# A change to a kernel

A Trainium2 kernel in raw Bass. Each change is traced through the code before it is run; then its result is given, and at the end why.

## The inputs

From the reference program:

~~~python
D_MODEL = 1024
BATCH = 1
SEQ = 256
DEPTH = 2
N_MEM = 256
HEAD_DIM = 64
N_MEM_HEADS = 4
MEM_WIDTH = N_MEM_HEADS * HEAD_DIM
CONV_WIDTH = D_MODEL - MEM_WIDTH
CONV_K = 3
N_Q_HEADS = CONV_WIDTH // HEAD_DIM
N_KV_HEADS = 4
GROUP = N_Q_HEADS // N_KV_HEADS
Q_WIDTH = N_Q_HEADS * HEAD_DIM
KV_WIDTH = N_KV_HEADS * HEAD_DIM
A_PROJ = 3 * CONV_WIDTH + MEM_WIDTH
B_PROJ = Q_WIDTH + MEM_WIDTH
WINDOW = 128
BLOCK = 128
REL_BUCKETS = 32
REL_MAX_DIST = 128
D_FF = ((8 * D_MODEL + 3 * 256 - 1) // (3 * 256)) * 256
N_A = DEPTH // 2
N_B = DEPTH - N_A
EPS = 1e-5
N_MIXERS = 2
N_ML_LAYERS = (DEPTH + 1) // 2
N_NSA_LAYERS = DEPTH // 2
RMS_EPS = 1e-6
LN_EPS = 1e-6
NEG_INF = -1e30
ML_INNER = 2 * D_MODEL
ML_HEADS = 4
ML_DH = ML_INNER // ML_HEADS
ML_CONV = 4
ML_QKV_BLK = 4
ML_NBLK = ML_INNER // ML_QKV_BLK
ML_CHUNK = 64
NSA_HEADS = 16
NSA_GROUPS = 4
NSA_HPG = NSA_HEADS // NSA_GROUPS
NSA_DK = 64
NSA_DV = 64
NSA_INNER = NSA_HEADS * NSA_DV
ROPE_DIM = NSA_DK // 4
def setup_inputs(seed=0):
    out = dict(first_inputs(seed))
    for name, value in second_inputs(seed + 1).items():
        if name != "x":
            out[name + "_2"] = value
    return out
def setup_inputs(seed=0):
    import zlib
    import numpy as np
    out = dict(_drawn_inputs(seed))
    spreads = {}
    factors = {'kv_norm': 3.934,
     'b_sinks': 6.75,
     'mem_norm': 7.967,
     'ml_conv_b_2': 3.077,
     'ml_ln_w_2': 5.395,
     'ml_skip_2': 8.0,
     'nsa_norm_2': 8.0,
     'nsa_b_gate_2': 8.0,
     'nsa_cmp_pe_2': 4.659,
     'final_norm_2': 2.957}
    for name, (base, spread) in spreads.items():
        noise = np.random.default_rng([zlib.crc32(name.encode()), seed]).standard_normal(out[name].shape)
        drawn = base * np.exp(spread * noise) if base else spread * noise
        out[name] = __import__('jax').numpy.asarray(drawn.astype(out[name].dtype))
    for name, factor in factors.items():
        out[name] = (out[name] * factor).astype(out[name].dtype)
    return out
~~~

## The kernel

This version passes the check below. Parts that the changes do not touch are left out, as marked.

~~~python
from contextlib import ExitStack
import numpy as np
import concourse.bass as bass
from concourse import mybir
F32 = mybir.dt.float32
F32R = mybir.dt.float32r
ALU = mybir.AluOpType
ACT = mybir.ActivationFunctionType
AX_X = mybir.AxisListType.X
P = 128
T = 256
D = 1024
KC = D // P
# ... lines 14 to 18 left out
EPS2 = 1e-6
# ... lines 20 to 25 left out
RING = 6
# ... lines 27 to 39 left out
        self.u, self.n, self.bank, self.free = u, n, bank, free
_units = 0
_chunks = []
def _plan(entries, banks):
    global _units
    out = {}
    for i, e in enumerate(entries):
# ... lines 47 to 50 left out
        bank = banks[len(out) % len(banks)] if isinstance(banks, list) else banks(e)
# ... lines 52 to 74 left out
OUT_ORDER = [("out", k) for k in range(KC)]
# ... lines 76 to 98 left out
PN_OUT = _plan(OUT_ORDER, [])
UNITS = _units
Z_BEFORE = [(4, 5), (6, 8), (9, 10), (11, 14)]
Z_BEHIND = [(5, 6), (8, 9), (10, 11), (14, 14)]
PAIRS = [("mem", 0, c) for c in range(2)] + [("swa", 0, c) for c in range(6)] + [("mem", 1, c) for c in range(2)]
PAIRS_A, PAIRS_B = (0, 2), (2, 10)
Y_A_SLOTS = [0, 1, 2, 3, 4, 6, 5, 7]
Y_FFN0 = 8
Y_B = Y_FFN0 + FG
Y_FFN1 = Y_B + 8
Y_ML = Y_FFN1 + FG
Y_N = Y_ML + ML_CH
Y_OF_PAIR = [Y_A_SLOTS.index(6), Y_A_SLOTS.index(7)] + [Y_B + i for i in range(8)] + [Y_N + i for i in range(8)]
S_ML = 2 * FG
# ... lines 113 to 119 stand in the diff
TURNED_B = (7, 6, 0, 4)
(Q_A, Q_FFN0, Q_KV, Q_FFN1, Q_FINAL1, Q_ML, Q_NSA, Q_FINAL2) = range(8)
ROW_A, ROW_MEM, ROW_F0, ROW_KV, ROW_F1, ROW_ML, ROW_NSA = range(7)
def swa_head(c, h):
    return 6 * (c // 3) + c % 3 + 3 * h
def pair_banks(t):
    return (0, 2) if t < PAIRS_A[1] else (2 * (t % 2), 2 * (t % 2) + 1)
def nsa_head(i):
    c, par = i // 2, i % 2
    return 4 * (2 * (c // 4) + par) + c % 4
def build(nc, xT, x_d, memT, mem_d, stream, cols_d, ident_d, causal_d, bias_d, swamask_d, rope_d, sel_d, bd_d, mlw_d,
          gsel_d, gatew_d, w1_d, w2_d, rows_d, out):
    with ExitStack() as ctx:
# ... lines 133 to 148 left out
        wh = own("wh", [P, RING, 1024], F32R)
        wl = own("wl", [P, RING, 1024], F32R)
        x = own("x", [P, 2, D])
# ... lines 152 to 154 left out
        xjunk = place("xjunk", xsq_at, [P, D])
        xo = place("xo", hxa_at, [P, D])
        grow2 = place("grow2", xsq_at + 4096, [P, D])
# ... lines 158 to 175 left out
        ssq = own("ssq", [P, 8, 2])
# ... lines 177 to 179 left out
        ms = own("ms", [P, 2])
# ... lines 181 to 191 left out
        B = region(16384)
# ... lines 193 to 197 left out
        ajunk = place("ajunk", A, [P, D])
# ... lines 199 to 202 left out
        memx = place("memx", C, [P, 2, D])
# ... lines 204 to 224 left out
        grow1 = place("grow1", C + 12288, [P, D])
        xg = place("xg", C, [P, 2, D])
# ... lines 227 to 262 left out
        w1 = place("w1", B, [P, 2, 16, P])
# ... lines 264 to 289 left out
        ps = ctx.enter_context(nc.psum_tensor("ps", [P, 8, 512], F32))
# ... lines 291 to 301 left out
        wh_ready, wl_ready, unit_done, proj_taken = (
            sem(n) for n in ("wh_ready", "wl_ready", "unit_done", "proj_taken"))
        consts_set, gain2_ready, gw_ready, bias_ready = (
            sem(n) for n in ("consts_set", "gain2_ready", "gw_ready", "bias_ready"))
        x_ready, memx_landed, mssq_ready, mstd_ready, mrt_ready, norms_landed, first_landed, half_hi, half_lo = (
            sem(n) for n in ("x_ready", "memx_landed", "mssq_ready", "mstd_ready", "mrt_ready", "norms_landed",
                             "first_landed", "half_hi", "half_lo"))
        x_turned, ssq_ready, std2_ready, rt2_ready, diag_ready, rrow_made, rrow_ready, x1_ready, out_ready, half_ready, xo_made, last_ready = (
            sem(n) for n in ("x_turned", "ssq_ready", "std2_ready", "rt2_ready", "diag_ready", "rrow_made",
                             "rrow_ready", "x1_ready", "out_ready", "half_ready", "xo_made", "last_ready"))
# ... lines 312 to 314 left out
        silu_ready, prod_ready, yhi_ready, y_ready, acc_done = (
            sem(n) for n in ("silu_ready", "prod_ready", "yhi_ready", "y_ready", "acc_done"))
# ... lines 317 to 369 left out
        def _(sp):
# ... lines 371 to 386 left out
            for u in range(RING, RING + RAW):
                load(u, u)
            sp.dma_start(memx[:], mem_d).then_inc(memx_landed, 16)
            for u in range(RING + RAW, 2 * RING):
                load(u, u)
            turns = PN["kc", 0].u // RING
            with sp.Fori(2, turns) as i:
                for s in range(RING):
                    load(RING * i + s, s)
            def fetch(src, dst, done):
                for h in (0, HD):
                    sp.dma_start(dst[h:h + 8, :], src[h + 8:h + 16, :]).then_inc(done, 16)
                    sp.dma_start(dst[h + 8:h + 16, :], src[h:h + 8, :]).then_inc(done, 16)
            k_at = {PN[e].u + 7: r for r, e in enumerate((("ks", 0), ("ks", 1), ("kw", 0), ("kw", 1), ("q", 0)))}
            q_at = {PN["q", c].u + d: c for c, d in zip(range(1, N_PAIRS), (8, 7, 6, 6, 6, 7, 7))}
            for u in range(RING * turns, UNITS):
# ... lines 403 to 414 left out
            for p in range(3):
                o = (slice(0, 512), slice(512, D), slice(0, 640))[p]
                sp.wait_ge(out_ready, p + 1)
                sp.dma_start(out[:, p // 2, o], x[:, 0, o] if p < 2 else xo[:, o]).then_inc(out_stored, 16)
            sp.wait_ge(out_stored, 64)
        @block.tensor
        def _(pe):
            def weights(u):
                pe.wait_ge(wl_ready, u + 1)
            def three(o, w_s, w_cols, act, hi, lo, start, stop=False):
                pe.matmul(o, wh[:, w_s, w_cols], act[hi], start=start, stop=False, skip_group_check=True)
                pe.matmul(o, wh[:, w_s, w_cols], act[lo], start=False, stop=False, skip_group_check=True)
                return pe.matmul(o, wl[:, w_s, w_cols], act[hi], start=False, stop=stop, skip_group_check=True)
            def project_to(u, s, bank, free, hx, first=None):
                if free is not None:
                    pe.wait_ge(proj_taken, free)
                weights(u)
                project_part(s, bank, hx, 0, KC, first).then_inc(unit_done, 1)
            def project_part(s, bank, hx, k0, k1, first=None):
                for k in range(k0, k1):
                    if first is not None:
                        pe.wait_ge(lo_ready, first + k + 1)
                    mm = three(ps[:, bank, 0:T], s % RING, slice(k * P, k * P + P), hx,
# ... lines 438 to 441 left out
            def project_tokens(c, hx, between=None):
                if c.free:
                    pe.wait_ge(proj_taken, c.free)
                for half in range(2):
                    weights(c.u + half)
                    s = (c.u + half) % RING
                    for kk in range(4):
                        k = 4 * half + kk
                        wc = slice(kk * 256, kk * 256 + 256)
                        for st in range(2):
                            o = ps[:, c.bank, st * T:st * T + T]
                            tok = slice(st * P, st * P + P)
                            pe.matmul(o, hx[:, k, 0, tok], wh[:, s, wc], start=(k == 0 and st == 0), stop=False,
                                      skip_group_check=True)
                            pe.matmul(o, hx[:, k, 1, tok], wh[:, s, wc], start=False, stop=False,
                                      skip_group_check=True)
                            mm = pe.matmul(o, hx[:, k, 0, tok], wl[:, s, wc], start=False, stop=(k == KC - 1),
                                           skip_group_check=True)
                    mm.then_inc(unit_done, 1)
                    if half == 0 and between is not None:
                        between()
            def accumulate(u, s, yk, first, last, order=BY_HALF, done=True):
                weights(u)
                for t, half in order:
                    tok = slice(t * P, t * P + P)
                    o = ps[:, 2 * t + half, :]
                    wc = slice(512 * half, 512 * half + 512)
                    pe.matmul(o, y[:, yk, 0, tok], wh[:, s % RING, wc], start=first, stop=False,
                              skip_group_check=True)
                    pe.matmul(o, y[:, yk, 1, tok], wh[:, s % RING, wc], start=False, stop=False,
                              skip_group_check=True)
                    mm = pe.matmul(o, y[:, yk, 0, tok], wl[:, s % RING, wc], start=False, stop=last,
                                   skip_group_check=True)
                    if last and (t, half) != (1, 1):
                        mm.then_inc(acc_done, 1)
                if done:
                    mm.then_inc(unit_done, 1)
            def turn_x(rnd, banks):
# ... lines 480 to 483 left out
                pe.wait_ge(x_ready, 4 * rnd + 2)
# ... lines 485 to 489 left out
                for t in range(2):
                    pe.wait_ge(x_ready, 4 * rnd + t + 3)
# ... lines 492 to 594 left out
            def both_parts(s, bank, hx, k):
                o, wc = ps[:, bank, :], slice(k * P, k * P + P)
                if k == 0:
                    pe.matmul(o, wh[:, s % RING, wc], hx[:, k, :, :], start=True, stop=False, skip_group_check=True)
                    return pe.matmul(o[:, 0:T], wl[:, s % RING, wc], hx[:, k, 0, :], start=False, stop=False,
                                     skip_group_check=True)
                pe.matmul(o[:, 0:T], wl[:, s % RING, wc], hx[:, k, 0, :], start=False, stop=False,
                          skip_group_check=True)
                return pe.matmul(o, wh[:, s % RING, wc], hx[:, k, :, :], start=False, stop=(k == KC - 1),
                                 skip_group_check=True)
            def ffn(plan, f, rnd, y0, hs, row):
                u0 = plan["gu", 0, 0]
                def gate_up(u, s, j):
# ... lines 608 to 610 left out
                    mm.then_inc(unit_done, 1)
# ... lines 612 to 628 left out
                for k in range(KC):
                    pe.wait_ge(lo_ready, 8 * hs + k + 1)
                    for j in range(2):
                        mm = both_parts(u0 + j, 4 + j, hxa, k)
                        if k == KC - 1:
                            mm.then_inc(unit_done, 1)
# ... lines 635 to 646 left out
            for j, e in enumerate(A_PRE):
# ... lines 648 to 651 left out
                elif j < 2:
# ... lines 653 to 658 left out
                    project_part(PA[e].u, PA[e].bank, hxa, KC // 2, KC, 0 if j == 0 else None).then_inc(unit_done, 1)
                elif e == A_FIRST[-1]:
# ... lines 661 to 664 left out
                    project_part(PA[e].u, PA[e].bank, hxa, KC // 2, KC).then_inc(unit_done, 1)
# ... lines 666 to 783 left out
            def ml_out(a, b):
                for c in range(a, b):
                    pe.wait_ge(y_ready, Y_ML + c + 1)
                    u = PM_OUT["out", c]
                    accumulate(u, u, c % 4, c == 0, c == ML_CH - 1)
            ml_rows(0)
            for h in range(ML_HEADS):
# ... lines 791 to 799 left out
                if h < ML_HEADS - 1:
# ... lines 801 to 807 left out
                    project_part(z.u, z.bank, hxa, 5, KC).then_inc(unit_done, 1)
                else:
# ... lines 810 to 812 left out
                    accumulate(u, u, 0, True, False, [(0, 0), (0, 1)], False)
                    ml_part(h)
                    accumulate(u, u, 0, True, False, [(1, 0), (1, 1)])
                ml_var(h)
            ml_out(1, ML_CH)
            def compress():
                pe.wait_ge(w1_landed, 16)
                pe.wait_ge(blk_ready, 4)
                for t in range(16):
                    for kv in range(2):
                        at = (16 * kv + t) * 4 * NCMP
                        mm = pe.matmul(ps[HD * kv:HD * kv + HD, 1, 0:P], blocks64[:, at:at + HD], w1[:, kv, t, :],
# ... lines 825 to 846 left out
            for j, e in enumerate(N_PRE):
# ... lines 848 to 939 left out
            def n_units(p, k):
                if k == 0 and len(N_FILL[p]) == 1:
                    c = PN[N_FILL[p][0]]
                    pe.wait_ge(proj_taken, c.free)
                    weights(c.u)
                    project_part(c.u % RING, c.bank, hxa, 0, KC // 2)
                    n_turn(2 * p - 1)
                    project_part(c.u % RING, c.bank, hxa, KC // 2, KC).then_inc(unit_done, 1)
                    return
                for e in N_FILL[p][k:k + 1]:
                    project(PN[e], hxa)
            def n_output(a, b):
                for k in range(a, b):
                    if k == 0:
                        pe.wait_ge(n_exp, 2 * N_PAIRS)
                        pe.wait_ge(proj_taken, PN["z", 7].n + 1)
# ... lines 956 to 971 stand in the diff
                    pe.wait_ge(y_ready, Y_N + k + 1)
                    weights(PN_OUT["out", k])
                    for half in range(2):
                        part(0, k, half)
# ... lines 976 to 982 stand in the diff
                    pe.wait_ge(cmp_ready, 2)
                if p >= 1:
                    n_turn(2 * p - 2)
                n_units(p, 0)
                if p == 0:
                    compress_out(1)
                elif len(N_FILL[p]) == 2:
                    n_turn(2 * p - 1)
                n_units(p, 1)
                if p >= 1:
                    n_values(p - 1)
# ... lines 994 to 1001 left out
        def _(act):
            link = Chain(act, act_chain)
            def split(v):
                if v >= RING:
                    act.wait_ge(unit_done, v - RING + 1)
                act.wait_ge(landed[v % RAW], 16 * (v // RAW + 1))
                act.activation(wh[:, v % RING, :], raw[:, v % RAW, :], ACT.Copy).then_inc(wh_ready, 1)
# ... lines 1009 to 1011 left out
            def ahead_in_loop(i, s):
                v = s + AHEAD
                act.wait_ge(unit_done, RING * i + (v - RING + 1))
                act.wait_ge(landed[v % RAW], 32 * i + 16 * (v // RAW + 1))
                act.activation(wh[:, v % RING, :], raw[:, v % RAW, :], ACT.Copy).then_inc(wh_ready, 1)
# ... lines 1017 to 1023 left out
            def square(q, t, junk=xjunk, src=x):
                act.activation(junk[:], src[:, t, :], ACT.Square, accum_out=ssq[:, q, t:t + 1]).then_inc(ssq_ready, 1)
                act.wait_ge(ssq_ready, 2 * q + t + 1)
            def square_sums(q, rnd):
                for t in range(2):
                    act.wait_ge(x_ready, 4 * rnd + 3 + t)
# ... lines 1030 to 1032 left out
            def root2(q, e):
                act.activation(std2[:, q, :], ssq[:, q, :], ACT.Sqrt, bias=eps[:, e:e + 1], scale=1.0 / D)\
                    .then_inc(std2_ready, 1)
            def highs(hx, gain, stage, turned, banks, before=None):
                for k in range(KC):
                    b, h = TURN_AT[k]
                    act.wait_ge(x_turned, 4 * turned + b + 1)
                    if before is not None:
# ... lines 1041 to 1098 left out
            def exps(t):
# ... lines 1100 to 1105 left out
                for h in range(2):
                    for st in range(2):
                        o = slice(st * T, st * T + T) if kind == "mem" else slice(st * P, st * P + P + st * P)
                        j = 2 * h + st
                        e = act.activation(prob[:, b, 512 * h + o.start:512 * h + o.stop], ps[:, banks[h], o], ACT.Exp,
                                           bias=nmax[:, b, j:j + 1], scale=1.0 if kind == "mem" else -1.0,
                                           accum_out=sums[:, b, j:j + 1])
# ... lines 1113 to 1130 left out
            def ffn(plan, f, q, y0, rnd, gain):
                u0 = plan["gu", 0, 0]
                def split_at(v, i):
                    if i is None:
                        split(v)
                        return
                    act.wait_ge(unit_done, 12 * i + (v - RING + 1))
                    act.wait_ge(landed[v % RAW], 64 * i + 16 * (v // RAW + 1))
                    act.activation(wh[:, v % RING, :], raw[:, v % RAW, :], ACT.Copy).then_inc(wh_ready, 1)
                def group(g, i=None):
                    def at(n, per):
                        return n if i is None else per * i + n
                    b = u0 + 6 * g - 2 if g else u0
                    def copy(n):
                        act.wait_ge(unit_done, at(b + 2 * n + 2, 12))
# ... lines 1146 to 1180 left out
            def split_half(u, half):
                o = slice(512 * half, 512 * half + 512)
                act.activation(wh[:, u, o], raw[:, u, o], ACT.Copy).then_inc(wh_ready if half else half_hi, 1)
# ... lines 1184 to 1207 left out
            for j, e in enumerate(A_PRE):
# ... lines 1209 to 1216 left out
                if j == 6:
                    act.wait_ge(memx_landed, 16)
                    for t in range(2):
                        act.activation(memx[:, t, :], memx[:, t, :], ACT.Square, accum_out=mssq[:, t:t + 1])\
                            .then_inc(mssq_ready, 1)
                    act.wait_ge(mssq_ready, 2)
                    act.activation(mstd, mssq, ACT.Sqrt, bias=eps[:, 0:1], scale=1.0 / D).then_inc(mstd_ready, 1)
# ... lines 1224 to 1244 left out
            for c in range(ML_CH + 3):
                if c < ML_CH:
                    if c == 0:
# ... lines 1248 to 1251 left out
                        for t in range(2):
                            e = act.activation(std2[:, Q_ML, t:t + 1], ssq[:, Q_ML, t:t + 1], ACT.Sqrt,
                                               bias=eps[:, 1:2], scale=ms[:, t:t + 1])
# ... lines 1255 to 1267 left out
                if c == 1:
                    ahead(PM["z", Z_EARLY[1]].u)
                    act.wait_ge(rt2_ready, Q_FINAL1 + 1)
# ... lines 1271 to 1274 left out
                if c >= 3:
# ... lines 1276 to 1278 left out
                    if b % 4 == 3:
                        act.wait_ge(v_done, b + 1)
                        for st in range(2):
                            act.activation(mvt[:, st, 512 * (b // 4):512 * (b // 4) + 512], ps[:, (2, 7)[st], :],
                                           ACT.Copy, scale=-1.0 / 512, accum_out=vmean[:, st:st + 1])\
# ... lines 1284 to 1292 left out
            link(act.activation(g_e[:], g_n[:], ACT.Exp))
# ... lines 1294 to 1313 left out
            for h in range(ML_HEADS):
# ... lines 1315 to 1326 left out
                for b in range(2):
                    e = act.activation(h_sq[:, 2 * b:2 * b + 2, :], ps[:, 6 + b, :], ACT.Square)
# ... lines 1329 to 1352 left out
            for j, e in enumerate(N_PRE):
# ... lines 1354 to 1363 left out
            def n_exps(t):
# ... lines 1365 to 1367 left out
                for st in range(2):
                    o = slice(st * P, st * P + P + st * P)
                    for b in range(2):
                        e = act.activation(nprob[:, t % 3, 384 * b + o.start:384 * b + o.stop],
                                           ps[:, 2 * (t % 2) + b, o], ACT.Exp, scale=-1.0,
                                           bias=nmax[:, t % 2, 2 * b + st:2 * b + st + 1],
                                           accum_out=sums2[:, t // 2 % 2, 4 * (t % 2) + 2 * b + st:
# ... lines 1375 to 1436 left out
                        act.activation(n_e[:, e[1] % 2, :], zs[:, e[1], :], ACT.Tanh, scale=0.5).then_inc(z_tanh, 1)
            ahead(PN["z", 6].u)
            n_high(N_PAIRS - 2)
            n_copy(2 * N_PAIRS - 1)
            ahead(PN["z", 7].u)
            ahead(PN_OUT["out", 0])
            n_high(N_PAIRS - 1)
            for k in range(1, KC):
                ahead(PN_OUT["out", k])
            root_table()
            act.wait_ge(x_ready, 4 * 5 + 2)
# ... lines 1448 to 1463 stand in the diff
        @block.vector
        def _(dve):
            link = Chain(dve, dve_chain)
            def low(s, wait):
                dve.wait_ge(wh_ready, wait)
                dve.tensor_tensor(wl[:, s % RING, :], raw[:, s % RAW, :], wh[:, s % RING, :].bitcast(F32),
                                  ALU.subtract).then_inc(wl_ready, 1)
            def ahead(u):
                if u + AHEAD < UNITS:
                    low(u + AHEAD, u + AHEAD + 1)
            def lows(src, hx, gain, stage, k0=0, k1=KC):
# ... lines 1475 to 1486 left out
            def invert2(q):
                dve.wait_ge(std2_ready, q + 1)
                dve.reciprocal(rt2[:, q, :], std2[:, q, :]).then_inc(rt2_ready, 1)
                dve.wait_ge(rt2_ready, q + 1)
# ... lines 1491 to 1494 left out
            def rows(row, bank, dst):
                dve.wait_ge(rrow_made, row + 1)
                dve.tensor_copy(dst[:], ps[:, bank, 0:T]).then_inc(rrow_ready, 1)
                dve.wait_ge(rrow_ready, row + 1)
            def take_from(u, bank, dst, r, scale=None):
                dve.wait_ge(unit_done, u + 1)
                src = ps[:, bank, 0:T]
                if scale is None:
                    dve.tensor_tensor(dst, src, r[:], ALU.mult).then_inc(proj_taken, 1)
                else:
                    dve.scalar_tensor_tensor(out=dst, in0=src, scalar=scale, in1=r[:], op0=ALU.mult,
# ... lines 1506 to 1510 left out
            def take(c, dst, r, scale=None):
                take_from(c.u, c.bank, dst, r, scale)
            def take_tokens(c, dst, r):
                dve.wait_ge(unit_done, c.u + 2)
                for st in range(2):
                    mm = dve.tensor_scalar(dst[:, st, :], ps[:, c.bank, st * T:st * T + T], r[:, st:st + 1],
                                           None, ALU.mult)
                mm.then_inc(proj_taken, 1)
            def residual(rnd, u_last, order=BY_HALF):
                for p, (t, half) in enumerate(order):
                    o = slice(512 * half, 512 * half + 512)
                    if p < 3:
                        dve.wait_ge(acc_done, 3 * rnd + p + 1)
                    else:
                        dve.wait_ge(unit_done, u_last + 1)
                    dve.tensor_tensor(x[:, t, o], x[:, t, o], ps[:, 2 * t + half, :], ALU.add).then_inc(x_ready, 1)
# ... lines 1527 to 1553 left out
            def maxima(t):
# ... lines 1555 to 1563 left out
                for h in range(2):
                    head = swa_head(c, h)
                    for st in range(2):
                        o = slice(st * P, st * P + P + st * P)
                        sa = ps[:, pair_banks(t)[h], o]
                        e = dve.tensor_tensor_reduce(out=sa, in0=sa, in1=biasm[:, head, o], scale=-1.0,
                                                     scalar=nsinks[:, head:head + 1], op0=ALU.add, op1=ALU.min,
                                                     accum_out=nm[:, 2 * h + st:2 * h + st + 1])
                e.then_inc(rowmax_ready, 1)
            def probs(t):
                b = t % 2
                dve.wait_ge(exp_ready, t + 1)
                if PAIRS[t][0] == "swa":
                    link(dve.tensor_tensor(sums[:, b, 0:4], sums[:, b, 0:4], esink[:, b, :], ALU.add))
                link(dve.reciprocal(coef[:, b, 0:4], sums[:, b, 0:4]))
# ... lines 1579 to 1587 left out
            def ffn(plan, f, q, y0, rnd, u_last, gain, stage, row, between, later=None):
                u0 = plan["gu", 0, 0]
                r2 = R[:].unsqueeze(1).to_broadcast([P, 2, T])
                def low_at(v, i):
                    low(v, v + 1 if i is None else 12 * i + (v + 1))
                def group(g, i=None):
                    def at(n, per):
                        return n if i is None else per * i + n
                    b = u0 + 6 * g - 2 if g else u0
                    def add_parts(n, dst):
                        dve.wait_ge(gu_copied, at(2 * FG * f + 2 * g + n + 1, 4))
                        dve.tensor_tensor(dst[:], ps[:, 4 + 2 * n:6 + 2 * n, 0:T], f_c[:, n, :, :], ALU.add)\
# ... lines 1600 to 1640 left out
                if later is not None:
# ... lines 1642 to 1646 left out
            dve.memset(eps[:, 1:2], EPS2)
            dve.memset(cu[:, 0:2], 0.0)
            dve.memset(eps[:, 2:3], 1.0).then_inc(consts_set, 1)
            def low_half(u, half):
                o = slice(512 * half, 512 * half + 512)
                dve.wait_ge(wh_ready if half else half_hi, u + 1)
                dve.tensor_tensor(wl[:, u, o], raw[:, u, o], wh[:, u, o].bitcast(F32), ALU.subtract)\
                    .then_inc(wl_ready if half else half_lo, 1)
# ... lines 1655 to 1667 left out
            def take_a(e):
# ... lines 1669 to 1681 left out
                link(dve.tensor_tensor(cu[:, 2:T + 2], t_u[:], t_c[:], ALU.mult))
                link(dve.tensor_scalar(t_y[:], cu[:, 0:T], col("aconv", j), None, ALU.mult))
                for tap in (1, 2):
                    link(dve.scalar_tensor_tensor(out=t_y[:], in0=cu[:, tap:tap + T],
                                                  scalar=col("aconv", 6 * tap + j), in1=t_y[:], op0=ALU.mult,
                                                  op1=ALU.add))
# ... lines 1688 to 1690 left out
            for j, e in enumerate(A_PRE):
# ... lines 1692 to 1716 left out
            def gate_weights():
                dve.wait_ge(consts_landed, 16 * 5)
                link(dve.tensor_copy(gwh[:], gatew[:]))
# ... lines 1720 to 1775 left out
            def score_weights():
                dve.wait_ge(mlw_landed, 16)
                link(dve.tensor_tensor(wkr, wkr, bdc[:, 0:ML_CH, :].unsqueeze(2).to_broadcast([P, ML_CH, 4, 4]), ALU.mult))
                link(dve.tensor_reduce(m4[:], wkr, AX_X, ALU.add))
# ... lines 1780 to 1782 left out
            def gate_sum_weights():
                link(dve.tensor_tensor(wifr, wifr, bdc.unsqueeze(2).to_broadcast([P, 3 * ML_CH, 8, 4]), ALU.mult))
# ... lines 1785 to 1805 left out
            for c in range(ML_CH + 4):
                if c < ML_CH:
# ... lines 1808 to 1833 left out
                    link(dve.tensor_scalar(cacc[:], xp[:, 0:T], col("mlconv", c), None, ALU.mult))
                    for tap in (1, 2, 3):
                        e = dve.scalar_tensor_tensor(out=cacc[:], in0=xp[:, tap:tap + T],
                                                     scalar=col("mlconv", ML_CH * tap + c), in1=cacc[:],
                                                     op0=ALU.mult, op1=ALU.add)
                        if tap < 3:
                            link(e)
# ... lines 1841 to 1852 left out
            dve.tensor_scalar(g_i[:], ps[0:4, 3, 0:T], col("bif", rows=slice(0, 4)), None, ALU.add)
            link(dve.tensor_scalar(g_f[:], ps[32:36, 3, 0:T], col("bif", rows=slice(32, 36)), None, ALU.add))
            link(dve.tensor_scalar(g_n[:], g_f[:], -1.0, None, ALU.mult))
            dve.tensor_tensor(g_n[:], g_n[:], g_f[:], ALU.min).then_inc(g_negabs, 1)
            dve.wait_ge(g_ln, 1)
            link(dve.tensor_scalar(g_n[:], g_f[:], 0.0, None, ALU.min))
            link(dve.memset(g_f[:], 1.0))
            link(dve.tensor_tensor(g_n[:], g_n[:], g_e[:], ALU.subtract))
            link(dve.tensor_tensor_scan(g_F[:], g_f[:], g_n[:], 0.0, ALU.mult, ALU.add))
            dve.tensor_tensor(g_g[:], g_i[:], g_F[:], ALU.subtract).then_inc(g_ready, 1)
            dve.wait_ge(g_ready, 1)
            link(dve.tensor_tensor_scan(g_M[:], g_g[:], g_g[:], 0.0, ALU.max, ALU.max))
            link(dve.tensor_tensor(g_n[:], g_F[:], g_M[:], ALU.add))
# ... lines 1866 to 1869 left out
            def decays(h):
                dve.wait_ge(ml_rows_made, h + 1)
                w = h_w[:, h % 2, :]
                dve.tensor_scalar(w[:, 0:T], ps[:, 2, 0:T], gcol[:, 0, h:h + 1], 0.0, ALU.add, ALU.min)
                dve.tensor_scalar(w[:, T:T + P], ps[:, 2, P:T], gcol[:, 1, h:h + 1], 0.0, ALU.add, ALU.min)\
# ... lines 1875 to 1897 left out
            def add_skip(h):
# ... lines 1899 to 1901 left out
                dve.tensor_tensor(xc, xc, h_sq[:], ALU.add).then_inc(ml_done, 1)
            def denominator(h):
                dve.wait_ge(ml_rows_copied, h + 1)
                dve.wait_ge(ml_summed, h + 1)
                link(dve.tensor_tensor(h_a[:], ps[:, 4, 0:T], h_em[:, h % 2, :], ALU.max))
# ... lines 1907 to 1915 left out
            for h in range(ML_HEADS):
# ... lines 1917 to 1940 left out
                link(dve.reciprocal(h_r[:], h_a[:]))
# ... lines 1942 to 1950 left out
                link(dve.scalar_tensor_tensor(out=h_t[:], in0=ps[:, 4, T:2 * T], scalar=1.0 / (32 * 512), in1=h_r[:],
# ... lines 1952 to 1956 left out
                link(dve.reciprocal(h_a[:], h_t[:]))
                if h == ML_HEADS - 1:
                    gated(8, 9)
                link(dve.tensor_tensor(h_a[:], h_a[:], h_r[:], ALU.mult))
# ... lines 1961 to 1979 left out
            def rotate():
# ... lines 1981 to 1983 left out
                link(dve.tensor_tensor(kk[:], kk[:], rope[:, 0, :].unsqueeze(1).to_broadcast([P, 4, T]), ALU.mult))
                dve.tensor_tensor(kk[:], kk[:], p4, ALU.add).then_inc(q_roped, 4)
                dve.tensor_tensor(nqr[:, 7, :], nqr[:, 7, :], rope[:, 1, :], ALU.mult)
                link(dve.tensor_tensor(nqr[:, 0, :], nq[:, 0, :], rope[:, 0, :], ALU.mult))
                dve.tensor_tensor(nqr[:, 0, :], nqr[:, 0, :], nqr[:, 7, :], ALU.add).then_inc(q_roped, 1)
            for j, e in enumerate(N_PRE):
# ... lines 1990 to 1999 left out
                if j == 11:
                    dve.wait_ge(gexp_ready, 1)
                    link(dve.tensor_scalar(gates[:], gates[:], 1.0, None, ALU.add))
                    link(dve.reciprocal(gates[:], gates[:]))
# ... lines 2004 to 2006 left out
                    link(b)
# ... lines 2008 to 2018 left out
                if j == 9:
                    dve.wait_ge(glog_turned, 1)
                    for st in range(2):
                        b = dve.scalar_tensor_tensor(out=gates[:, st, :], in0=ps[:, 4, 64 + 48 * st:112 + 48 * st],
                                                     scalar=rt2[:, Q_NSA, st:st + 1], in1=col("bgate", 0, 48),
                                                     op0=ALU.mult, op1=ALU.add)
# ... lines 2025 to 2034 left out
            def n_maxima(t):
                dve.wait_ge(n_scored, t + 1)
                if t % 4 < 2:
# ... lines 2038 to 2040 left out
                    dve.tensor_tensor(cs[:, :, 2 * (t % 2):2 * (t % 2) + 2, :].rearrange("p q s n -> p q (s n)"),
                                      ps[:, 2 * (t % 2), 384:384 + 2 * n2].rearrange("p (q c) -> p q c", q=2),
                                      col("cmpmask", 0, n2).unsqueeze(1).to_broadcast([P, 2, n2]), ALU.add)\
                        .then_inc(cs_made, 1)
                for b in range(2):
                    for st in range(2):
                        sa = ps[:, 2 * (t % 2) + b, st * P:st * P + P + st * P]
                        e = dve.tensor_tensor_reduce(out=sa, in0=sa, in1=causal[:, P - st * P:2 * P], scale=-1.0,
                                                     scalar=-NEG, op0=ALU.add, op1=ALU.min,
                                                     accum_out=nmax[:, t % 2, 2 * b + st:2 * b + st + 1])
                e.then_inc(n_max, 1)
            def n_cmp_shift(p):
# ... lines 2053 to 2055 left out
                link(dve.tensor_reduce(sum8, c8, AX_X, ALU.max))
                dve.tensor_tensor(c8, c8, sum8.unsqueeze(2).to_broadcast([P, 8, NCMP]), ALU.subtract)\
                    .then_inc(n_cmax, 1)
            def n_cmp_probs(p):
# ... lines 2060 to 2064 left out
                link(dve.tensor_reduce(sum8, c8, AX_X, ALU.add))
                link(dve.reciprocal(coef8, sum8))
# ... lines 2067 to 2071 left out
                link(e)
# ... lines 2073 to 2078 left out
            def n_probs(t, n):
# ... lines 2080 to 2086 left out
                link(dve.reciprocal(cf, sums2[:, p % 2, a]))
# ... lines 2088 to 2098 left out
            def n_gate(c):
                dve.wait_ge(z_tanh, c + 1)
                dve.scalar_tensor_tensor(out=zs[:, c, :], in0=n_e[:, c % 2, :], scalar=1.0, in1=zs[:, c, :], op0=ALU.add,
# ... lines 2102 to 2142 left out
                    elif p >= 3:
                        ahead(PN["z", p].u)
                if p >= 2:
                    low_part(n_y[:], p - 2, Y_N + p - 2)
            n_gate(N_PAIRS - 2)
            ahead(PN["z", 6].u)
            low_part(n_y[:], N_PAIRS - 2, Y_N + N_PAIRS - 2)
            ahead(PN["z", 7].u)
            n_gate(N_PAIRS - 1)
            ahead(PN_OUT["out", 0])
            low_part(n_y[:], N_PAIRS - 1, Y_N + N_PAIRS - 1)
            for k in range(1, KC - 1):
# ... lines 2155 to 2167 stand in the diff
                dve.wait_ge(rt2_ready, Q_FINAL2 + t + 1)
            add(0)
            add(1)
            invert_token(0)
            for half in range(2):
# ... lines 2173 to 2188 stand in the diff
            pool.wait_ge(unit_done, PF0["gu", 0, 0])
            for dst, src in ((causal[:], causal_d), (rope[:], rope_d), (sel4[:], sel_d),
                             (w2[:], w2_d), (gatew[:], gatew_d)):
                pool.dma_start(dst, src).then_inc(consts_landed, 16)
            pool.wait_ge(lo_ready, 8)
            pool.dma_start(swamask[:], swamask_d).then_inc(swamask_landed, 16)
            pool.wait_ge(swamask_landed, 16)
            for h in range(12):
                pool.wait_ge(unit_done, PF0["gu", 0, 0] + 8 + 4 * h)
                pool.dma_start(biasm[:, h, :], bias_d[:, h, :]).then_inc(bias_landed, 16)
                pool.wait_ge(bias_landed, 16 * (h + 1))
                nc.gpsimd.tensor_tensor(biasm[:, h, :], biasm[:, h, :], swamask[:], ALU.add).then_inc(bias_ready, 1)
            pool.wait_ge(x_ready, 12)
# ... lines 2202 to 2205 left out
            pool.wait_ge(ssq_ready, 2 * Q_ML + 2)
            pool.dma_start(gsel[:], gsel_d).then_inc(gsel_landed, 16)
            def skip(h):
# ... lines 2209 to 2211 left out
                nc.gpsimd.tensor_tensor(xc, xc, h_sq[:], ALU.add).then_inc(ml_done, 1)
# ... lines 2213 to 2220 left out
            pool.dma_start(w1[:], w1_d).then_inc(w1_landed, 16)
            pool.wait_ge(x_ready, 20)
            pool.dma_start(grow2[:], rows_d[1]).then_inc(grow2_landed, 16)
            def blocks(kv, kc):
                view = (kraw, vraw)[kv][:, kc, :].rearrange("p (b a q) -> p a b q", a=8, q=2)
                for par in range(2):
                    rows = slice(HD * par, HD * par + HD)
                    pos = col("pe", 32 * kv, 32, rows).rearrange("p (a q) -> p a q", q=2)
                    for q in range(2):
                        for th in range(2):
                            e = nc.gpsimd.tensor_tensor(
                                blk[HD * q:HD * q + HD, kv, 8 * th:8 * th + 8, 2 * kc + par, :],
                                view[rows, :, th:th + NCMP, q],
                                pos[:, 8 * th:8 * th + 8, q].unsqueeze(2).to_broadcast([HD, 8, NCMP]), ALU.add)
# ... lines 2235 to 2243 left out
            pool.wait_ge(ssq_ready, 2 * Q_NSA + 2)
# ... lines 2245 to 2247 left out
            for c in range(1, N_PAIRS):
# ... lines 2249 to 2255 left out
                nc.gpsimd.tensor_tensor(nqr[:, c, :], nqr[:, c, :], partner[:], ALU.add).then_inc(q_roped, 1)
# ... lines 2257 to 2321 left out
def lay_out(a):
# ... lines 2323 to 2387 left out
    for part in range(4):
        for m in range(4):
            gsel[32 * part + m, m] = gsel[32 * part + 4 + m, 32 + m] = 1
    gatew = np.asarray(a["nsa_w_in_2"])[0][:, 3584:3632].reshape(KC, P, 48).transpose(1, 0, 2)
    w1 = np.asarray(a["nsa_cmp_w1_2"])[0].reshape(2, 16, P, P).transpose(2, 0, 1, 3)
    w2 = np.asarray(a["nsa_cmp_w2_2"])[0].transpose(1, 0, 2)
    return {
        "xT": np.asarray(a["x"])[0].reshape(T, KC, P).transpose(2, 1, 0),
        "x": np.asarray(a["x"])[0].reshape(2, P, D).transpose(1, 0, 2),
        "memT": np.asarray(a["mem"])[0].reshape(T, KC, P).transpose(2, 1, 0),
        "mem": np.asarray(a["mem"])[0].reshape(2, P, D).transpose(1, 0, 2),
        "stream": stream_units(a), "cols": cols, "ident": np.eye(P, dtype=f),
        "causal": np.concatenate([np.zeros((P, P), f), np.where(j <= q, 0, NEG).astype(f)], 1), "bias": bias, "swamask": np.where(ok, 0, NEG).astype(f),
        "rope": rope, "sel": sel, "bd": bd, "mlw": mlw, "gsel": gsel, "gatew": gatew, "w1": w1, "w2": w2,
        "rows": np.stack([np.broadcast_to(np.asarray(a[n]), (P, D)) for n in ("final_norm", "final_norm_2")]),
    }
def kernel(**inputs):
# ... lines 2405 to 2411 left out
    out = nc.dram_tensor("out_dram", (P, 2, D), F32, kind="ExternalOutput").ap()
# ... lines 2413 to 2415 left out
    return np.ascontiguousarray(got.transpose(1, 0, 2).reshape(1, T, D))
~~~

## The check

Each version is built for the chip and then run in the instruction-level simulator with its race detector on. The run must end, and the outputs must be finite and agree with the reference within bounds. A version can fail by a data race, a semaphore race, a deadlock, NaN or inf, wrong values, a read of memory that it has not written, or a refusal by the build. The simulator fills memory that was never written with NaN and refuses most reads of bytes that still belong to an earlier tile.

## Change 1, to the kernel above

~~~diff
--- before.py
+++ after.py
@@ -113,7 +113,7 @@
 M_ML = CONV_CH
 M_N = M_ML + ML_CH
 BY_HALF = ((0, 0), (1, 0), (0, 1), (1, 1))
-BY_TOKEN = ((0, 0), (0, 1), (1, 0), (1, 1))
+LAST_PARTS = ((0, 0, 512), (0, 512, D), (1, 0, 512), (1, 512, 768), (1, 768, D))
 TURN_AT = ((0, 0), (1, 0), (1, 1), (0, 1), (2, 0), (2, 1), (3, 0), (3, 1))
 TURN_ORDER = (0, 3, 1, 2)
 TURNED = (6, 7, 0, 1)
@@ -956,16 +956,17 @@
                     pe.wait_ge(y_ready, Y_N + k + 1)
                     accumulate(PN_OUT["out", k], PN_OUT["out", k], k, k == 0, False)
             def n_output_tokens(a):
-                def part(t, k, half):
+                def part(t, k, half, quarter=None):
                     s = PN_OUT["out", k] % RING
                     tok = slice(t * P, t * P + P)
-                    o = ps[:, 2 * t + half, :]
-                    wc = slice(512 * half, 512 * half + 512)
+                    w0, w1 = (0, 512) if quarter is None else (256 * quarter, 256 * quarter + 256)
+                    o = ps[:, 2 * t + half, w0:w1]
+                    wc = slice(512 * half + w0, 512 * half + w1)
                     pe.matmul(o, y[:, k, 0, tok], wh[:, s, wc], start=False, stop=False, skip_group_check=True)
                     pe.matmul(o, y[:, k, 1, tok], wh[:, s, wc], start=False, stop=False, skip_group_check=True)
                     mm = pe.matmul(o, y[:, k, 0, tok], wl[:, s, wc], start=False, stop=(k == KC - 1),
                                    skip_group_check=True)
-                    if k == KC - 1 and (t, half) != (1, 1):
+                    if k == KC - 1 and quarter != 1:
                         mm.then_inc(acc_done, 1)
                     return mm
                 for k in range(a, KC):
@@ -976,7 +977,9 @@
                 for k in range(a, KC):
                     part(1, k, 0)
                 for k in range(a, KC):
-                    part(1, k, 1).then_inc(unit_done, 1)
+                    part(1, k, 1, 0)
+                for k in range(a, KC):
+                    part(1, k, 1, 1).then_inc(unit_done, 1)
             for p in range(N_PAIRS):
                 n_scores(p)
                 if p == 1:
@@ -1448,16 +1451,17 @@
             square(Q_FINAL2, 0)
             act.activation(std2[:, Q_FINAL2, 0:1], ssq[:, Q_FINAL2, 0:1], ACT.Sqrt, bias=eps[:, 1:2],
                            scale=1.0 / D).then_inc(std2_ready, 1)
-            for half, dst in enumerate((ms[:, 0:1], ssq[:, Q_FINAL2, 1:2])):
-                o = slice(512 * half, 512 * half + 512)
-                act.wait_ge(x_ready, 4 * 5 + 3 + half)
-                act.activation(xjunk[:, o], x[:, 1, o], ACT.Square, accum_out=dst).then_inc(ssq_ready, 1)
-            act.wait_ge(ssq_ready, 2 * Q_FINAL2 + 3)
+            act.wait_ge(rt2_ready, Q_FINAL2 + 1)
+            for p, dst in ((2, ms[:, 0:1]), (3, ssq[:, Q_FINAL2, 0:1]), (4, ssq[:, Q_FINAL2, 1:2])):
+                t, a, b = LAST_PARTS[p]
+                act.wait_ge(x_ready, 4 * 5 + p + 1)
+                act.activation(xjunk[:, a:b], x[:, t, a:b], ACT.Square, accum_out=dst).then_inc(ssq_ready, 1)
+            act.wait_ge(ssq_ready, 2 * Q_FINAL2 + 4)
             act.wait_ge(half_ready, 1)
             act.activation(std2[:, Q_FINAL2, 1:2], ssq[:, Q_FINAL2, 1:2], ACT.Sqrt, bias=ms[:, 1:2],
                            scale=1.0 / D).then_inc(std2_ready, 1)
             act.wait_ge(rt2_ready, Q_FINAL2 + 2)
-            act.wait_ge(xo_made, 2)
+            act.wait_ge(xo_made, 3)
             act.activation(xo[:, 640:D], xo[:, 640:D], ACT.Copy, scale=rt2[:, Q_FINAL2, 1:2]).then_inc(last_ready, 1)
             act.wait_ge(last_ready, 1)
             act.dma_start(out[:, 1, 640:D], xo[:, 640:D]).then_inc(out_stored, 16)
@@ -2155,13 +2159,17 @@
                 ahead(PN_OUT["out", k])
             dve.wait_ge(grow2_landed, 16)
             def add(p):
-                t, half = BY_TOKEN[p]
-                o = slice(512 * half, 512 * half + 512)
-                if p < 3:
+                t, a, b = LAST_PARTS[p]
+                if p < 4:
                     dve.wait_ge(acc_done, 3 * 5 + p + 1)
                 else:
                     dve.wait_ge(unit_done, UNITS)
-                dve.tensor_tensor(x[:, t, o], x[:, t, o], ps[:, 2 * t + half, :], ALU.add).then_inc(x_ready, 1)
+                dve.tensor_tensor(x[:, t, a:b], x[:, t, a:b], ps[:, 2 * t + a // 512, a % 512:a % 512 + b - a],
+                                  ALU.add).then_inc(x_ready, 1)
+            def by_gain(p):
+                t, a, b = LAST_PARTS[p]
+                dve.wait_ge(x_ready, 4 * 5 + p + 1)
+                dve.tensor_tensor(xo[:, a:b], x[:, t, a:b], grow2[:, a:b], ALU.mult).then_inc(xo_made, 1)
             def invert_token(t):
                 dve.wait_ge(std2_ready, Q_FINAL2 + t + 1)
                 dve.reciprocal(rt2[:, Q_FINAL2, t:t + 1], std2[:, Q_FINAL2, t:t + 1]).then_inc(rt2_ready, 1)
@@ -2173,16 +2181,19 @@
                 o = slice(512 * half, 512 * half + 512)
                 dve.scalar_tensor_tensor(out=x[:, 0, o], in0=x[:, 0, o], scalar=rt2[:, Q_FINAL2, 0:1], in1=grow2[:, o],
                                          op0=ALU.mult, op1=ALU.mult).then_inc(out_ready, 1)
-            for half in range(2):
-                o = slice(512 * half, 512 * half + 512)
-                add(2 + half)
-                dve.wait_ge(x_ready, 4 * 5 + 3 + half)
-                dve.tensor_tensor(xo[:, o], x[:, 1, o], grow2[:, o], ALU.mult).then_inc(xo_made, 1)
-                if half == 0:
-                    dve.wait_ge(ssq_ready, 2 * Q_FINAL2 + 2)
-                    dve.tensor_scalar(ms[:, 1:2], ms[:, 0:1], 1.0 / D, EPS2, ALU.mult, ALU.add).then_inc(half_ready, 1)
+            add(2)
+            add(3)
+            by_gain(2)
+            dve.wait_ge(ssq_ready, 2 * Q_FINAL2 + 2)
+            link(dve.tensor_scalar(ms[:, 1:2], ms[:, 0:1], 1.0 / D, EPS2, ALU.mult, ALU.add))
+            add(4)
+            dve.wait_ge(ssq_ready, 2 * Q_FINAL2 + 3)
+            dve.scalar_tensor_tensor(out=ms[:, 1:2], in0=ssq[:, Q_FINAL2, 0:1], scalar=1.0 / D, in1=ms[:, 1:2],
+                                     op0=ALU.mult, op1=ALU.add).then_inc(half_ready, 1)
+            by_gain(3)
+            by_gain(4)
             invert_token(1)
-            dve.wait_ge(xo_made, 2)
+            dve.wait_ge(xo_made, 3)
             dve.tensor_scalar(xo[:, 0:640], xo[:, 0:640], rt2[:, Q_FINAL2, 1:2], None, ALU.mult).then_inc(out_ready, 1)
         @block.gpsimd
         def _(pool):
~~~

### Trace

1. Hunks in the diff's order.
 - `BY_TOKEN` (four parts) becomes `LAST_PARTS` (five). Parts 3 and 4 are token 1, columns 512:768 and 768:1024.
 - PE `part` gains `quarter`, narrowing PSUM and weight columns to 256. The `acc_done` condition becomes `quarter != 1`.
 - The token 1, half 1 pass splits into quarter 0 and quarter 1 passes, and only the latter increments `unit_done`.
 - ACT takes three squares (parts 2, 3, 4) into `ms[:, 0:1]`, `ssq[.., 0:1]` and `ssq[.., 1:2]`. It waits `rt2_ready`, `x_ready`, `ssq_ready` 18 and `xo_made` 3.
 - DVE `add` works by column range, and `by_gain` is new.
 - The DVE tail adds a second partial sum into `ms[:, 1:2]`, increments `half_ready` once, and waits `xo_made` 3.

2. `acc_done` count. Five earlier rounds give 3 each, so 15. In the last round the k = 7 matmuls of (0,0), (0,1), (1,0) and (1,1, quarter 0) increment, giving 16, 17, 18, 19. `add` waits `3 * 5 + p + 1` for p < 4: 16 to 19. The calls with quarter `None` satisfy `quarter != 1`. The counts match.

3. `unit_done`. Is a unit still counted once? `part(1, k, 1, 1).then_inc(unit_done, 1)` runs once for each k from a to 7, and quarter 0 has no such increment. The final value is UNITS, as `add(4)` waits. No matmul receives both increments, since `acc_done` is skipped for quarter 1.

4. PSUM slices. Quarter 0: `w0, w1 = 0, 256`, `o = ps[:, 3, 0:256]`, weights 512:768. Quarter 1: `ps[:, 3, 256:512]`, weights 768:1024. `add(3)`: a = 512, bank 2 + 1 = 3, columns 0:256. `add(4)`: a % 512 = 256, columns 256:512 of bank 3. Shapes agree at 256. All late matmuls use `start=False`; bank 3 was opened by `accumulate(..., k == 0, False)`, so the bits are set over its 512 columns and quarter matmuls add. Accumulation is arithmetically right.

5. Who else is in bank 3 when `add(3)` runs? Formerly each part filled a whole bank: (0,0) bank 0, (0,1) bank 1, (1,0) bank 2, (1,1) bank 3, and each add read its bank after PE had moved to another. Now the k = 7 matmul of quarter 0 raises `acc_done` to 19. Next on PE, with no wait between, is `for k in range(a, KC): part(1, k, 1, 1)`: three matmuls per k, each writing `ps[:, 3, 256:512]` on all 128 partitions.
 DVE has `add(2)` (released at 18), then `add(3)`, which waits for 19 and reads `ps[:, 3, 0:256]`. Nothing makes DVE wait for quarter 1 before this read, and nothing makes PE wait for `x_ready` 24 before quarter 1.

6. Do the disjoint columns save it? The Trainium skill's PSUM page says TensorE writing and VectorE reading one bank × 32-partition quadrant at once raises `PSUM_COLLISION`, also at disjoint columns, with wrong data in the reader. Both accesses here cover all four quadrants of bank 3. Only different banks or different quadrants would be exempt.

7. Is the overlap real in time? `add(2)` is released before quarter 0 of token 1 starts, and a 512-column fp32 PSUM add costs roughly 0.7 µs by the skill's one-per-cycle rate. DVE may thus already be waiting for 19, or arrive shortly after. Quarter 1 has 3·(8 − a) matmuls of 256 columns; the value of `a` is at a call that is left out, but at least one k remains. PE continues immediately after the increment, so the windows meet on the natural schedule. Even where they did not, no semaphore orders the pair.

8. Do `add(4)` and the other adds share this? `add(4)` waits for `unit_done` UNITS, when PE has finished. `add(2)` reads bank 2 while PE writes bank 3. `add(0)` and `add(1)` read banks 0 and 1 with PE in later banks. Only `add(3)` is exposed.

9. `x_ready`. 20 before the round; adds give 21 to 25. ACT waits `4 * 5 + p + 1` = 23, 24, 25 for p = 2, 3, 4. `by_gain` waits the same numbers. All increments come from DVE in order. Satisfied.

10. `ssq_ready`. `square(Q_FINAL2, 0)` ends at 15; squares of parts 2, 3, 4 give 16, 17, 18. DVE waits 16 before reading `ms[:, 0:1]` and 17 before reading `ssq[:, 7, 0:1]`; ACT waits 18 = `2 * Q_FINAL2 + 4` before its Sqrt on `ssq[.., 1:2]`.
 Is `ssq[.., 0:1]` overwritten while the token 0 Sqrt reads it? `act.wait_ge(rt2_ready, Q_FINAL2 + 1)` stands first, and that value comes from `invert_token(0)`, itself after `std2_ready` 8. The read is closed.

11. `ms[:, 1:2]`: the first `tensor_scalar` is in `link`, whose body is left out; then `scalar_tensor_tensor` reads and rewrites it, then `half_ready` 1, after which ACT uses it as bias. The sum is (part 2)/D + EPS2 + (part 3)/D, and the Sqrt adds (part 4)/D. Mathematically the full token 1 mean square.

12. `xo`. `by_gain` writes 0:512, 512:768 and 768:1024, raising `xo_made` to 3. Both scalings, 0:640 by DVE and 640:1024 by ACT, wait for 3. They touch disjoint columns. `xjunk` is 4096 bytes and `grow2` begins 4096 past it, so the squares spare the gain.

13. Deadlock? DVE waits for ssq 16 after `add(3)`, ACT needs only x 23. DVE waits for 17 after `add(4)`, ACT needs x 24. ACT waits `half_ready` after its squares, and DVE reaches it without needing `std2` 9. No cycle.

14. Weighing: counts, values and buffers hold up. The one fault is the unordered DVE read of `ps[:, 3, 0:256]` beside PE writes of `ps[:, 3, 256:512]`, a bank conflict. The remaining doubt is whether the detector judges by bank or by bytes; the bytes are disjoint. The forecast is a race reported on PSUM bank 3.

Verdict before the run: it fails with a data race (chance of passing: 27 in 100).

### Result

The version failed with a data race.

~~~text
PsumBankConflict: PSUM bank conflict (core 0): DVE READ(ps) and the earlier PE WRITE(ps) both use PSUM bank 3, partitions 0-31, and nothing orders them: the earlier instruction is PE instruction #5642 and engine DVE is only synchronized with PE instructions through #5630.
Prior Instruction I-5812 :  PE Matmult out=[dt.float32@ps_set+1792:[[4096, 128], [1, 256]]] in=[dt.float32r@wl_51_set+1792:[[6144, 128], [1, 256]], dt.float32r@y_86_set+3712:[[4096, 128], [1, 128]]] start_tensor_calc=False stop_tensor_calc=True tile_size=(128, 128) tile_position=(0, 0)  update:S[unit_done]++1
Current Instruction I-9453 : DVE TensorTensor wait:S[acc_done]>=19 out=[dt.float32@x_52_set+1536:[[2048, 128], [1, 256]]] in=[dt.float32@x_52_set+1536:[[2048, 128], [1, 256]], dt.float32@ps_set+1536:[[4096, 128], [1, 256]]] op=AluOpType.add  update:S[x_ready]++1
~~~

## Trying a fix

Step 5 found it: the DVE add waiting `acc_done` >= 19 is `add(3)`; PE #5642, which increments `unit_done`, ends quarter 1. DVE is synchronized only through #5630, twelve instructions earlier. PE needs `x_ready` 24 before quarter 1; step 8 clears the other adds.

~~~diff
--- before.py
+++ after.py
@@ -979,4 +979,5 @@
                 for k in range(a, KC):
                     part(1, k, 1, 0)
+                pe.wait_ge(x_ready, 4 * 5 + 4)
                 for k in range(a, KC):
                     part(1, k, 1, 1).then_inc(unit_done, 1)
~~~

`add(3)` raises `x_ready` to 24 after its read, so quarter 1 is ordered behind it. The five parts and separate squares remain. The new risk is a cycle, but DVE up to `add(3)` needs only quarter 0 and ACT's token 0 work, which waits for 22. The increment to 25 follows `unit_done` UNITS and hence this wait. A fault hidden in the new tail remains possible, but its printed counts hold. Chance of passing: 92 in 100.

The patched version passed the check.

The run confirms that the wait closes the bank 3 conflict and that the tail completes; it was not run on a chip. It cures the fault, giving up quarter 1's overlap with `add(3)` and the DVE work queued before it. "PE needs `x_ready` 24" is too strong: another bank would also separate the accesses. "needs only quarter 0 and ACT's token 0 work" omits `dve.wait_ge(grow2_landed, 16)`. No other add needs mending.

## Why change 1 failed

The deciding rule is stated by the message and by the Trainium skill's PSUM page: accesses by two engines are judged by bank and quadrant, not by bytes. Before the change there were no quarters: the last round's `add(3)` read bank 3 only after `unit_done` reached UNITS. A chip would be harmed where the two accesses overlap in time: the page reports the collision error, and mostly wrong data for the reader. That is not run for this kernel.

The trace in hindsight. The forecast was right, by the right cause. Steps 5 and 6 decided it, and what they say of the missing wait and of disjoint columns holds. Step 5 is loose where it says that each add formerly read its bank after PE had moved to another: for bank 3 the add waited for `unit_done` UNITS, when PE had finished. The recount agrees on `acc_done` 16 to 19, `x_ready` 21 to 25, `ssq_ready` 15 to 18 and `xo_made` 3. The result settles step 14's doubt: the checker judges by bank. Step 7 left `a` open because its call is left out; the message's instruction numbers fit four remaining k, so `a` is likely 4. Its claim of overlap in time is an estimate; the verdict needed neither, since one remaining k suffices. Step 11 rested on the left-out body of `link`; the patched version passed with that chain in place.

To carry over. When one PSUM bank's output is split so that another engine drains the first columns early, check that the matmul engine's later writes go to another bank or another quadrant, or are ordered with that read; disjoint columns in one bank and quadrant do not separate them.
